# A change to a kernel

A Trainium2 kernel in Tile for eight cores. Each change is traced through the code before it is run; then its result is given, and at the end why.

## The inputs

From the reference program:

~~~python
D_MODEL = 2048
BATCH = 1
SEQ = 256
DEPTH = 2
N_MEM = 256
N_A_LAYERS = DEPTH // 2
N_B_LAYERS = DEPTH - N_A_LAYERS
GLA_HEADS = 4
GLA_DK = D_MODEL // 8
GLA_DV = 3 * D_MODEL // 16
GLA_QK_WIDTH = GLA_HEADS * GLA_DK
GLA_V_WIDTH = GLA_HEADS * GLA_DV
GLA_GATE_RANK = 16
GLA_GATE_TAU = 16.0
GLA_CHUNK = 64
FOX_HEADS = 12
FOX_HEAD_DIM = D_MODEL // 16
FOX_WIDTH = FOX_HEADS * FOX_HEAD_DIM
FOX_BLOCK = 128
MEM_HEADS = 4
MEM_HEAD_DIM = D_MODEL // 16
MEM_WIDTH = MEM_HEADS * MEM_HEAD_DIM
A_MIX_WIDTH = GLA_V_WIDTH + MEM_WIDTH
B_MIX_WIDTH = FOX_WIDTH + MEM_WIDTH
A_IN_WIDTH = 2 * GLA_QK_WIDTH + GLA_V_WIDTH + GLA_GATE_RANK + GLA_V_WIDTH + MEM_WIDTH
B_IN_WIDTH = FOX_WIDTH + MEM_WIDTH
FFN_HIDDEN = 11 * D_MODEL // 4
CONV_WIDTH = 3
EPS = 1e-6
kernel_name = 'hybrid_gla_fox_yoco_block'
_drawn_inputs = setup_float32
def setup_float32(seed: int = 0) -> dict:
    key = jax.random.key(0)
    ks = jax.random.split(key, 24)
    def nrm(k, shape, scale):
        return jax.random.normal(k, shape, jnp.float32) * scale
    out_scale = (2.0 * DEPTH) ** -0.5
    return {
        'x': nrm(ks[0], (BATCH, SEQ, D_MODEL), 1.0),
        'mem': nrm(ks[1], (BATCH, N_MEM, D_MODEL), 1.0),
        'norm_mix': 1.0 + nrm(ks[2], (DEPTH, D_MODEL), 0.02),
        'norm_ffn': 1.0 + nrm(ks[3], (DEPTH, D_MODEL), 0.02),
        'norm_mem': 1.0 + nrm(ks[4], (D_MODEL,), 0.02),
        'norm_final': 1.0 + nrm(ks[5], (D_MODEL,), 0.02),
        'mem_w_kv': nrm(ks[6], (DEPTH, D_MODEL, 2 * MEM_WIDTH), D_MODEL ** -0.5),
        'gla_w_in': nrm(ks[7], (N_A_LAYERS, D_MODEL, A_IN_WIDTH), D_MODEL ** -0.5),
        'gla_w_gate_up': nrm(ks[8], (N_A_LAYERS, GLA_GATE_RANK, GLA_QK_WIDTH), GLA_GATE_RANK ** -0.5),
        'gla_b_gate': 1.0 + nrm(ks[9], (N_A_LAYERS, GLA_QK_WIDTH), 0.5),
        'gla_norm': 1.0 + nrm(ks[10], (N_A_LAYERS, GLA_V_WIDTH), 0.02),
        'gla_w_out': nrm(ks[11], (N_A_LAYERS, A_MIX_WIDTH, D_MODEL), A_MIX_WIDTH ** -0.5 * out_scale),
        'fox_kv_norm': 1.0 + nrm(ks[12], (D_MODEL,), 0.02),
        'fox_w_kv': nrm(ks[13], (D_MODEL, 2 * FOX_WIDTH + FOX_HEADS), D_MODEL ** -0.5),
        'fox_b_f': 3.0 + nrm(ks[14], (FOX_HEADS,), 1.0),
        'fox_w_in': nrm(ks[15], (N_B_LAYERS, D_MODEL, B_IN_WIDTH), D_MODEL ** -0.5),
        'fox_w_out': nrm(ks[16], (N_B_LAYERS, B_MIX_WIDTH, D_MODEL), B_MIX_WIDTH ** -0.5 * out_scale),
        'ffn_w_up': nrm(ks[17], (DEPTH, D_MODEL, 2 * FFN_HIDDEN), D_MODEL ** -0.5),
        'ffn_conv_w': nrm(ks[18], (DEPTH, CONV_WIDTH, 2 * FFN_HIDDEN), CONV_WIDTH ** -0.5),
        'ffn_conv_b': nrm(ks[19], (DEPTH, 2 * FFN_HIDDEN), 0.01),
        'ffn_w_down': nrm(ks[20], (DEPTH, FFN_HIDDEN, D_MODEL), FFN_HIDDEN ** -0.5 * out_scale),
    }
def setup_float32(seed=0):
    import zlib
    import numpy as np
    out = dict(_drawn_inputs(seed))
    spreads = {}
    factors = {'norm_mix': 4.762,
     'norm_ffn': 4.94,
     'norm_mem': 8.0,
     'norm_final': 2.743,
     'gla_norm': 8.0,
     'fox_kv_norm': 8.0,
     'ffn_conv_b': 8.0}
    for name, (base, spread) in spreads.items():
        noise = np.random.default_rng([zlib.crc32(name.encode()), seed]).standard_normal(out[name].shape)
        drawn = base * np.exp(spread * noise) if base else spread * noise
        out[name] = __import__('jax').numpy.asarray(drawn.astype(out[name].dtype))
    for name, factor in factors.items():
        out[name] = (out[name] * factor).astype(out[name].dtype)
    return out
def setup_inputs():
    return {k: jnp.asarray(v).astype(jnp.bfloat16) for k, v in setup_float32(0).items()}
~~~

## The kernel

This version passes the check below. Parts that the changes do not touch are left out, as marked.

~~~python
import contextlib
import functools
import ml_dtypes
import numpy as np
import concourse.bass as bass
from concourse import mybir
BF = mybir.dt.bfloat16
HF = mybir.dt.float16
F32 = mybir.dt.float32
AF = mybir.ActivationFunctionType
OP = mybir.AluOpType
AX = mybir.AxisListType
# ... lines 13 to 58 left out
def kernel(tc, ins, outs):
# ... lines 60 to 65 left out
    V, S, T = nc.vector, nc.scalar, nc.tensor
# ... lines 67 to 71 left out
    with ctx:
        ctx.enter_context(tc.manual_schedule())
        sb = ctx.enter_context(tc.sbuf_pool(name="sb", bufs=1))
# ... lines 75 to 77 left out
        def mm(shape, dt=F32):
            return psm.tile(shape, dt, name="mm", tag="mm")
# ... lines 80 to 83 left out
        pending = []
        def hold(ins):
            pending.append(ins)
        def wload(out, in_, **kw):
            d = nc.sync.dma_start(out=out, in_=in_, **kw)
            while pending:
                tc.add_manual_dep(d.ins, pending.pop().ins.name, SYNC, reason="behind the exchange")
            n = depth[0]
            if len(chain) >= n:
                tc.add_manual_dep(d.ins, chain[-n].ins.name, SYNC, reason="throttle")
            chain.append(d)
            return d
# ... lines 96 to 104 left out
        for hb in range(2):
# ... lines 106 to 113 left out
        S.activation(out=warm[:], in_=warm[:], func=AF.Exp)
# ... lines 115 to 135 left out
        def small_loads2():
            G.dma_start(out=fl[:], in_=flags_d[bass.ds(gpid, 1), :, :].rearrange("o p f -> p (o f)"))
            G.dma_start(out=xsl[:], in_=ins["x"][0, :, bass.ds(gpid * 256, 256)].rearrange("(b p) c -> p b c", p=128))
            for l in range(2):
                for half in range(2):
                    G.dma_start(out=cwr[l * 4:l * 4 + 3, half, :],
                                in_=ins["ffn_conv_w"][l, :, bass.ds(gpid * 704 + half * 5632, 704)])
                    G.dma_start(out=cwr[l * 4 + 3:l * 4 + 4, half, :],
                                in_=ins["ffn_conv_b"][l:l + 1, bass.ds(gpid * 704 + half * 5632, 704)])
        def small_loads3():
            G.dma_start(out=bfox[:], in_=ins["fox_b_f"][bass.ds((gpid % 6) * 2, 2)].rearrange("(o c) -> o c", o=1), cond=gpid < 6)
# ... lines 147 to 149 left out
        def norm_a1(src, nm, tag, fin=True):
            xn = wp.tile([128, 2048], HF, name="xn" + nm, tag=tag)
            ssq = sb.tile([128, 2], F32, name="ssq", tag="ssq", bufs=2)
            S.activation(out=xn[:, 0:1024], in_=src[:, 0:1024], func=AF.Square, accum_out=ssq[:, 0:1])
            V.scalar_tensor_tensor(out=xn[:, 1024:2048], in0=src[:, 1024:2048], scalar=1.0, in1=src[:, 1024:2048],
                                   op0=OP.mult, op1=OP.mult, accum_out=ssq[:, 1:2])
            r = sb.tile([128, 1], F32, name="r" + nm, tag="rstd", bufs=4)
            if fin:
                norm_r(ssq, r)
            return xn, r, ssq
        def norm_r(ssq, r):
            tot = sb.tile([128, 1], F32, name="tot", tag="tot", bufs=2)
            V.scalar_tensor_tensor(out=tot[:], in0=ssq[:, 0:1], scalar=EPS * 2048.0, in1=ssq[:, 1:2], op0=OP.add, op1=OP.add)
            nc.gpsimd.tensor_tensor(out=r[:], in0=tot[:], in1=mhalf[:], op=OP.pow)
        def norm_a2(src, st):
            xn, r, _ = st
            V.tensor_scalar(out=xn[:], in0=src[:], scalar1=r[:], scalar2=2048.0 ** 0.5, op0=OP.mult, op1=OP.mult)
# ... lines 167 to 179 left out
        def warm_pe(n):
            pz = psm.tile([128, 512], F32, name="mm", tag="mm")
# ... lines 182 to 190 left out
        def load_cols(tile, c0, src, width, nsplit, **kw):
            n = 16 // nsplit
            for g in range(nsplit):
                wload(tile[:, g * n:(g + 1) * n, c0:c0 + width],
                      src[g * n * 128:(g + 1) * n * 128, :].rearrange("(k p) c -> p k c", p=128), **kw)
        w_in = ins["gla_w_in"]
        wvo = wp.tile([128, 2, 16, 272], BF, name="wvo", tag="wa")
        load_cols(wvo[:, 0], 0, w_in[0, :, 3584:3600], 16, 1)
        load_cols(wvo[:, 0], 16, w_in[0, :, bass.ds(pid * 192 + 2048, 256)], 256, 2)
        wq0 = wp.tile([128, 16, 256], BF, name="wq0", tag="wb")
        load_cols(wq0, 0, w_in[0, :, bass.ds(head * 256, 256)], 256, 2)
        wk0 = wp.tile([128, 16, 256], BF, name="wk0", tag="wc")
        mt = [sb.tile([128, 2048], BF, name=f"mt{hb}", tag=f"evm{hb}") for hb in range(2)]
        wload(mt[0][:], ins["mem"][0, 0:128, :])
        load_cols(wk0, 0, w_in[0, :, bass.ds(head * 256 + 1024, 256)], 256, 2)
        wload(mt[1][:], ins["mem"][0, 128:256, :])
        wm = wp.tile([128, 16, 320], BF, name="wm", tag="wm")
        wmq, wmkv = wm[:, :, 0:128], wm[:, :, 128:320]
        load_cols(wm, 0, w_in[0, :, bass.ds(head * 128 + 5136, 128)], 128, 2)
        load_cols(wm, 128, ins["mem_w_kv"][0, :, bass.ds(head * 128, 128)], 128, 2)
        load_cols(wm, 256, ins["mem_w_kv"][0, :, bass.ds(pid * 64 + 512, 64)], 64, 1)
        load_cols(wvo[:, 1], 0, w_in[0, :, bass.ds(pid * 192 + 3600, 256)], 256, 2)
        wo0 = wp.tile([128, 8, 2, 256], BF, name="wo0", tag="wd")
        gw = ins["gla_w_out"]
        for g in range(2):
            wload(wo0[:, g * 4:(g + 1) * 4, 0, :],
                  gw[0, g * 768:(g + 1) * 768, :].rearrange("(r q) c -> q r c", q=192)[0:128])
        wload(wo0[0:64, :, 1, :], gw[0, 0:1536, :].rearrange("(r q) c -> q r c", q=192)[128:192])
        wload(wo0[64:128, :, 1, :], gw[0, 1536:2048, :].rearrange("(r q) c -> q r c", q=64))
        CH = [(0, 384), (384, 320)]
        def load_up_jobs(l):
            up, jobs = {}, []
            n = 2 if l else 4
            for ch, (c0, w) in enumerate(CH):
                for part in range(2):
                    t = wp.tile([128, 16, w], BF, name=f"up{l}_{ch}{part}", tag=f"up{ch}{part}")
                    src = ins["ffn_w_up"][l, :, bass.ds(pid * 704 + part * 5632 + c0, w)]
                    for k in range(0, 16, n):
                        jobs.append((t[:, k:k + n, :], src[k * 128:(k + n) * 128, :].rearrange("(k p) c -> p k c", p=128)))
                    up[ch, part] = t
            return up, jobs
        def run_jobs(jobs, n):
            for _ in range(n):
# ... lines 234 to 248 stand in the diff
        V.tensor_copy(out=gM[:], in_=ps[:])
        gT = sb.tile([128, 64], F32, name="gT")
        g_mix0, g_mix1, g_mem, g_kv = gM[:, 0:16], gM[:, 16:32], gT[:, 0:16], gT[:, 16:32]
        g_ffn = [gT[:, 32:34], gT[:, 34:36]]
# ... lines 253 to 258 left out
        isfox, ismem, selp = fl[:, 0:1], fl[:, 1:2], fl[:, 2:10]
        g_kve = sb.tile([128, 16], F32, name="g_kve")
        maskl = sb.tile([128, 2, 256], BF, name="maskl")
        cw = sb.tile([128, 11, 8], F32, name="cw")
        def prep_conv():
# ... lines 264 to 270 left out
            V.tensor_scalar(out=cw[:, 5:10, :], in0=cw[:, 5:10, :], scalar1=0.5, scalar2=None, op0=OP.mult)
            V.tensor_scalar(out=cw[64:128, 10, :], in0=cw[64:128, 10, :], scalar1=0.5, scalar2=None, op0=OP.mult)
        def prep_flags():
            V.tensor_scalar(out=g_kve[:], in0=g_kv, scalar1=isfox, scalar2=ismem, op0=OP.mult, op1=OP.add)
        def prep_mask():
            V.tensor_scalar(out=maskl[:].rearrange("p b k -> p (b k)"), in0=caus, scalar1=isfox, scalar2=None, op0=OP.mult)
        def rstd(ss, n, name):
            r = sb.tile([128, 1], F32, name=name, tag="rstd", bufs=4)
            nc.gpsimd.tensor_scalar(out=r[:], in0=ss, scalar1=EPS * n, scalar2=None, op0=OP.add)
            nc.gpsimd.tensor_tensor(out=r[:], in0=r[:], in1=mhalf[:], op=OP.pow)
            return r
        def norm_b(xn, gain, dst, hb, gs=(0, 1, 2, 3), von=(0, 2)):
            for g in gs:
                ps = mm([128, 4, 128], HF)
# ... lines 285 to 287 left out
                if g in von:
                    V.tensor_tensor(out=dst[:, g * 4:(g + 1) * 4, hb * 128:(hb + 1) * 128], in0=ps[:],
                                    in1=gain[:, g * 4:(g + 1) * 4].unsqueeze(2).to_broadcast([128, 4, 128]), op=OP.mult)
                else:
                    for j in range(4):
# ... lines 293 to 299 stand in the diff
            for m in range(2):
                for b in range(2):
                    T.transpose(ps[:, m, b, :], xsl[:, b, m * 128:(m + 1) * 128], ident)
            V.tensor_copy(out=xs[:], in_=ps[:].rearrange("p m b t -> p m (b t)"))
        class Exchange:
# ... lines 305 to 316 left out
            def send(self, tag, src, **kw):
                ev = self.ev[tag]
                inc = self.cc.remote_dma_broadcast_einops(ev[:], src, remote_sem=self.sem[tag], **kw)
                self.cc.wait_inc(self.sem[tag], inc, acquire=[ev[:]])
                return ev
        def bcast(tag, src):
            return Exchange.cur.send(tag, src, repeat="R p f -> S p R f")
        def a2a(tag, src):
            return Exchange.cur.send(tag, src, rearrange="R p S f -> S p R f")
        ctx.callback(lambda: Exchange.cur.cm.__exit__(None, None, None))
        MX = [("m0", 256, HF), ("x0", 129, F32), ("m1", 256, HF), ("x1", 129, F32)]
        def softmax_a(ps):
# ... lines 329 to 332 left out
            S.activation(out=p[:], in_=ps, func=AF.Exp, bias=nmx[:], accum_out=sume[:])
            return p, sume
        def softmax_p(ps):
            return softmax_b(softmax_a(ps))
        def softmax_b(st):
            p, sume = st
            rs = sb.tile([128, 1], F32, name="rs", tag="rs", bufs=4)
            V.reciprocal(out=rs[:], in_=sume[:])
            V.tensor_scalar(out=p[:], in0=p[:], scalar1=rs[:], scalar2=None, op0=OP.mult)
            return p
        def softmax_t(p):
            pp = sm([128, 2, 128], HF)
            for b in range(2):
                T.transpose(pp[:, b, :], p[:, b * 128:(b + 1) * 128], identh[:])
# ... lines 347 to 353 stand in the diff
        gate = sb.tile([128, 2, 256], HF, name="gate", tag="g0")
        qg = sb.tile([128, 2, 256], HF, name="qg", tag="g1")
        kg = sb.tile([128, 2, 256], HF, name="kg", tag="g2")
        vg = sb.tile([128, 2, 192], HF, name="vg")
# ... lines 358 to 360 left out
        qE = [sb.tile([128, 2, 8, 128], HF, name=f"qE{h}", tag=f"Y{h}", bufs=1) for h in range(2)]
        scr = [wp.tile([128, 5120], HF, name=f"scr{h}", tag=f"up1{h}") for h in range(2)]
# ... lines 363 to 365 left out
        msgs = [sb.tile([128, 2, 128], HF, name=f"msg{h}", tag=f"msg{h}", bufs=1) for h in range(2)]
        def ts(hb):
            return slice(hb * 128, hb * 128 + 128)
        glr = sb.tile([128, 2, 16], HF, name="glr")
        def gla_vg(hb):
            p = mm([128, 208])
            for kt in range(16):
                T.matmul(p[:], lhsT=h0[:, kt, ts(hb)], rhs=wvo[:, 0, kt, 0:208], start=kt == 0, stop=kt == 15)
            V.tensor_copy(out=glr[:, hb, :], in_=p[:, 0:16])
            S.activation(out=vg[:, hb, :], in_=p[:, 16:208], func=AF.Copy)
        def gla_gate(fill):
            pg = sm([16, 256], HF)
            for hb in range(2):
                T.transpose(pg[:, ts(hb)], glr[:, hb, :], identh[:])
            glT = sb.tile([16, 256], HF, name="glT")
            V.tensor_copy(out=glT[:], in_=pg[:])
            gp = mm([128, 2, 256])
            for hb in range(2):
                T.matmul(gp[:, hb, :], lhsT=glT[:, ts(hb)], rhs=wgu[:], start=True, stop=False)
# ... lines 385 to 387 left out
            S.activation(out=ab[:], in_=gp[:], func=AF.Abs)
            S.activation(out=ab[:], in_=ab[:], func=AF.Exp, scale=-1.0)
            S.activation(out=ab[:], in_=ab[:], func=AF.Ln, bias=1.0)
            V.scalar_tensor_tensor(out=gate[:], in0=gp[:], scalar=0.0, in1=ab[:], op0=OP.min, op1=OP.subtract)
        def gla_qk(w, dst, scale, ms=(0, 1), act=(0,)):
            for m in ms:
                p = mm([128, 256])
                for kt in range(16):
                    T.matmul(p[:], lhsT=w[:, kt, m * 128:(m + 1) * 128], rhs=h0[:, kt, 0:256], start=kt == 0, stop=kt == 15)
                if m in act:
                    S.activation(out=dst[:, m, :], in_=p[:], func=AF.Copy, scale=scale)
                else:
                    V.tensor_scalar(out=dst[:, m, :], in0=p[:], scalar1=scale, scalar2=None, op0=OP.mult)
        def gla_exp(hb):
            E = Es[hb]
            for d in range(2):
                gd = gate[:, hb, d * 128:(d + 1) * 128]
                for half in range(2):
                    pe = mm([128, 512])
# ... lines 407 to 412 left out
                    S.activation(out=E[:, d, half * 4:half * 4 + 4, :], in_=pe[:].rearrange("p (l t) -> p l t", l=4), func=AF.Exp)
            return E
        def gla_qE(hb, E):
            nq = 8 if hb == 1 else 7
            for d in range(2):
                V.tensor_tensor(out=qE[hb][:, d, 0:nq, :], in0=E[:, d, 0:nq, :],
                                in1=qg[:, d:d + 1, ts(hb)].to_broadcast([128, nq, 128]), op=OP.mult)
        def gla_kE(hb, E):
            nk = 8 if hb == 0 else 7
            for d in range(2):
                V.tensor_tensor(out=kE[hb][:, d, 0:nk, :], in0=E[:, d, 0:nk, :],
                                in1=kg[:, d:d + 1, ts(hb)].to_broadcast([128, nk, 128]), op=OP.mult)
        def gla_att(hb):
            pas = []
            for half in range(2):
                pa = sm([128, 4, 128])
                for j in range(4):
                    L = half * 4 + j
                    for d in range(2):
                        if L < 7:
                            T.matmul(pa[:, j, :], lhsT=kE[hb][:, d, L, :], rhs=qE[hb][:, d, L, :], start=d == 0, stop=d == 1)
                        else:
                            T.matmul(pa[:, j, :], lhsT=kg[:, d, ts(hb)], rhs=qg[:, d, ts(hb)], start=d == 0, stop=d == 1)
                pas.append(pa)
            return pas
        def gla_mask(hb, pas):
            attm = attms[hb]
            for half in range(2):
                V.tensor_tensor(out=attm[:, half * 4:half * 4 + 4, :], in0=pas[half][:], in1=maskt[:, half * 4:half * 4 + 4, :], op=OP.mult)
            return attm
        kdT = sb.tile([128, 2, 128], HF, name="kdT")
        def gla_state_t():
            kd = mm([128, 2, 128], HF)
            for d in range(2):
                T.transpose(kd[:, d, :], kE[0][:, d, 7, :], identh[:])
            S.activation(out=kdT[:], in_=kd[:], func=AF.Copy)
        def gla_state():
            pst = mm([128, 2, 192])
            for d in range(2):
                T.matmul(pst[:, d, :], lhsT=kdT[:, d, :], rhs=vg[:, 0, :], start=True, stop=True)
            S.activation(out=state[:], in_=pst[:], func=AF.Copy)
        def gla_o(hb, attm):
            po = mm([128, 192])
            for L in range(8):
                T.matmul(po[:], lhsT=attm[:, L, :], rhs=vg[:, hb, :], start=L == 0, stop=(L == 7 and hb == 0))
            if hb == 1:
                for d in range(2):
                    T.matmul(po[:], lhsT=qE[1][:, d, 7, :], rhs=state[:, d, :], start=False, stop=d == 1)
            junk = sb.tile([128, 192], HF, name="ojunk", tag="ojunk", bufs=2)
            S.activation(out=junk[:], in_=po[:], func=AF.Square, accum_out=oss[:, hb:hb + 1])
            V.tensor_copy(out=osb[:, hb, :], in_=po[:])
        def gla_norm(ev):
            tmp8 = sb.tile([128, 2, 8], F32, name="tmp8")
            tot = sb.tile([128, 2], F32, name="otot")
            V.tensor_tensor(out=tmp8[:], in0=ev[:].rearrange("p r h -> p h r"), in1=selp.unsqueeze(1).to_broadcast([128, 2, 8]), op=OP.mult)
            V.tensor_reduce(out=tot[:], in_=tmp8[:], axis=AX.X, op=OP.add)
            r = sb.tile([128, 2], F32, name="ro")
            V.tensor_scalar(out=tot[:], in0=tot[:], scalar1=EPS * 384.0, scalar2=None, op0=OP.add)
            nc.gpsimd.tensor_tensor(out=r[:], in0=tot[:], in1=mhalf[:].to_broadcast([128, 2]), op=OP.pow)
            for hb in range(2):
                V.tensor_scalar(out=osb[:, hb, :], in0=osb[:, hb, :], scalar1=r[:, hb:hb + 1], scalar2=0.5 * 384.0 ** 0.5,
                                op0=OP.mult, op1=OP.mult)
        def gla_og(hb):
            p = mm([128, 192])
            for kt in range(16):
                T.matmul(p[:], lhsT=h0[:, kt, ts(hb)], rhs=wvo[:, 1, kt, 0:192], start=kt == 0, stop=kt == 15)
            th = sb.tile([128, 192], HF, name="th", tag="th", bufs=2)
            S.activation(out=th[:], in_=p[:], func=AF.Tanh, scale=0.5)
            V.scalar_tensor_tensor(out=sg[:, hb, :], in0=th[:], scalar=1.0, in1=p[:], op0=OP.add, op1=OP.mult)
        def gla_msg(hb):
            msg = msgs[hb]
            og = sb.tile([128, 192], HF, name="og", tag="og", bufs=2)
            V.tensor_tensor(out=og[:], in0=osb[:, hb, :], in1=sg[:, hb, :], op=OP.mult)
# ... lines 486 to 488 left out
            V.tensor_scalar(out=msg[:, 0, :], in0=pt[:, 0, :], scalar1=g_gn[:, 0:1], scalar2=None, op0=OP.mult)
            hold(V.tensor_scalar(out=msg[0:64, 1, :], in0=pt[0:64, 1, :], scalar1=g_gn[0:64, 1:2], scalar2=None, op0=OP.mult))
            return bcast(f"m{hb}", msg[:].rearrange("p m t -> p (m t)"))
        mqT = sb.tile([128, 256], HF, name="mqT")
        def mem_k():
            pk = mm([128, 256])
            for kt in range(16):
                T.matmul(pk[:], lhsT=wmkv[:, kt, 0:128], rhs=memT[:, kt, :], start=kt == 0, stop=kt == 15)
            S.activation(out=mkT[:], in_=pk[:], func=AF.Copy)
        def mem_v():
            for b in range(2):
                pv = mm([128, 64])
                for kt in range(16):
                    T.matmul(pv[:], lhsT=memT[:, kt, b * 128:(b + 1) * 128], rhs=wmkv[:, kt, 128:192], start=kt == 0, stop=kt == 15)
                S.activation(out=mv[:, b, :], in_=pv[:], func=AF.Copy)
        def mem_q():
            pq = mm([128, 256])
            for kt in range(16):
                T.matmul(pq[:], lhsT=wmq[:, kt, :], rhs=h0[:, kt, 0:256], start=kt == 0, stop=kt == 15)
            S.activation(out=mqT[:], in_=pq[:], func=AF.Copy, scale=128.0 ** -0.5)
        def mem_scores(hb):
            sc = mm([128, 256])
            T.matmul(sc[:], lhsT=mqT[:, ts(hb)], rhs=mkT[:], start=True, stop=True)
            return softmax_a(sc[:])
        def mem_pv(hb, ps):
            pT = softmax_t(ps[hb])
            po = sm([128, 128])
            for b in range(2):
                T.matmul(po[64:128, :], lhsT=mv[:, b, :], rhs=pT[:, b, :], start=b == 0, stop=b == 1)
            V.tensor_copy(out=msgs[hb][64:128, 1, :], in_=po[64:128, :])
        def fx1(hb, add, gain):
            cur = xs[:, :, ts(hb)]
            V.tensor_add(out=cur, in0=add, in1=cur)
            msgf = sb.tile([128, 129], F32, name="xmsg", tag=f"xmsg{hb}", bufs=1)
            msg = msgf[:].bitcast(HF)
            sq = sb.tile([128, 2, 128], BF, name="sq", tag="sq", bufs=2)
            S.activation(out=sq[:], in_=cur, func=AF.Square)
            if gain is None:
                V.tensor_copy(out=msg[:, 0:256].rearrange("p (m t) -> p m t", m=2), in_=cur)
            else:
# ... lines 529 to 542 stand in the diff
            V.tensor_reduce(out=tot[:], in_=ev[:, :, 128:129].rearrange("p r o -> p (r o)"), axis=AX.X, op=OP.add)
            r = sb.tile([128, 1], F32, name="rx", tag="rx", bufs=2)
            nc.gpsimd.tensor_tensor(out=r[:], in0=tot[:], in1=mhalf[:], op=OP.pow)
            return r
        def rc2(r):
            pr = sm([128, 128])
            T.matmul(pr[:], lhsT=r[:].to_broadcast([128, 128]), rhs=identf[:], start=True, stop=True)
            Rt = sb.tile([128, 1, 128], HF, name="R", tag="R", bufs=2)
            S.activation(out=Rt[:, 0, :], in_=pr[:], func=AF.Copy, scale=2048.0 ** 0.5)
            return Rt
        def scale_in(ev, Rt, dst, c0):
            for g in range(2):
                V.tensor_tensor(out=dst[:, g * 8:(g + 1) * 8, c0:c0 + 128].rearrange("p (r m) t -> p r m t", m=2),
                                in0=ev[:, g * 4:(g + 1) * 4, :].bitcast(HF)[:, :, 0:256].rearrange("p r (m t) -> p r m t", m=2),
                                in1=Rt[:].unsqueeze(1).to_broadcast([128, 4, 2, 128]), op=OP.mult)
        def out_proj(ev, wo):
            p = mm([128, 2, 128])
            for m in range(2):
                for r in range(8):
                    for kt in range(2):
                        T.matmul(p[:, m, :], lhsT=wo[:, r, kt, m * 128:(m + 1) * 128], rhs=ev[:, r, kt * 128:(kt + 1) * 128],
                                 start=(r == 0 and kt == 0), stop=(r == 7 and kt == 1))
            return p[:]
        upt = [None, None]
        hids = [sb.tile([128, 6, 128], HF, name=f"hid{h}") for h in range(2)]
        for h in range(2):
            V.memset(hids[h][64:128, 5, :], 0.0)
        def make_upt(l, up):
            t = sb.tile([128, 16, 128], BF, name="upt", tag="upt")
            for part in range(2):
                V.tensor_copy(out=t[:, :, part * 64:part * 64 + 64], in_=up[1, part][:, :, 256:320])
            upt[l] = t
        def ffn_up(hb, l, up, hF, hooks={}):
            hid = hids[hb]
            ya_ = [None]
            def finish(i, j, part, m, p):
                c = lambda tap: cw[:, m, l * 4 + tap:l * 4 + tap + 1]
                a = sb.tile([128, 128], HF, name="ca", tag="ca", bufs=3)
                S.activation(out=a[:], in_=p[:, 2:130], func=AF.Identity, scale=c(2), bias=c(3))
                b = sb.tile([128, 128], HF, name="cc", tag="cc", bufs=3)
                S.activation(out=b[:], in_=p[:, 1:129], func=AF.Copy, scale=c(1))
                y = sb.tile([128, 128], HF, name="cb", tag="cb", bufs=4)
                V.scalar_tensor_tensor(out=y[:], in0=p[:, 0:128], scalar=c(0), in1=a[:], op0=OP.mult, op1=OP.add)
# ... lines 586 to 598 left out
                if part == 1 or j == 5:
                    th = sb.tile([128, 128], HF, name="fth", tag="fth", bufs=2)
                    S.activation(out=th[0:n, :], in_=ya[0:n, :], func=AF.Tanh, scale=0.5)
                    V.scalar_tensor_tensor(out=th[0:n, :], in0=th[0:n, :], scalar=1.0, in1=ya[0:n, :], op0=OP.add, op1=OP.mult)
                    V.tensor_tensor(out=hid[0:n, j, :], in0=th[0:n, :], in1=yv_[0:n, :], op=OP.mult)
            post = None
            for i in range(11):
                j, part = (i // 2, i % 2) if i < 6 else (5, 0) if i == 6 else ((i - 1) // 2, (i - 1) % 2)
                m = j + 5 * part if j < 5 else 10
                p = mm([128, 130])
                for kt in range(16):
# ... lines 610 to 615 left out
                    T.matmul(p[:], lhsT=lw, rhs=hF[:, kt, hb * 128:hb * 128 + 130], start=kt == 0, stop=kt == 15)
                if post is not None:
                    post()
                post = functools.partial(finish, i, j, part, m, p)
                for f in hooks.get(i, ()):
                    f()
            post()
# ... lines 623 to 628 stand in the diff
                    o = g * 4 + q
                    for kt in ks:
                        T.matmul(pp[g][:, q, :], lhsT=dn[kt][:, o * 128:(o + 1) * 128], rhs=hid[:, kt, :], start=(kt == 0 and q == 0), stop=(kt == 4 and q == 3))
            def evac(g):
                src = pp[g][:].rearrange("p (s m) t -> p s (m t)", s=2)
                if g < 3:
                    if g == 1:
                        V.tensor_copy(out=Y[:, g * 2:g * 2 + 2, :], in_=src)
# ... lines 637 to 644 stand in the diff
            part(1, [0, 1, 2, 5])
            part(0, [3, 4])
            evac(0)
            part(1, [3, 4])
            evac(1)
# ... lines 650 to 655 stand in the diff
            V.tensor_add(out=t1[:], in0=ev[:, 0:4, :], in1=ev[:, 4:8, :])
            t2 = sb.tile([128, 2, 256], F32, name="t2", tag="t2", bufs=1)
            V.tensor_add(out=t2[:], in0=t1[:, 0:2, :], in1=t1[:, 2:4, :])
            t3 = sb.tile([128, 256], F32, name="t3", tag="t3", bufs=2)
# ... lines 660 to 666 stand in the diff
        norm_b(xa[0], g_mix0, h0, 0, von=(0, 2, 3))
        norm_b(xb[0], g_mix0, h0, 1, von=(0, 2))
        gla_vg(0)
        gla_vg(1)
# ... lines 671 to 680 left out
        norm_b(ma[0], g_mem, memT, 0, (0, 1), (0, 1))
        mb = norm_a1(mt[1], "m1", "up01", False)
# ... lines 683 to 696 left out
        norm_b(ma[0], g_mem, memT, 0, (2, 3), ())
# ... lines 698 to 701 left out
        norm_b(mb[0], g_mem, memT, 1, (0, 1), (1,))
        gla_o(0, at0)
        gla_o(1, at1)
        up0, jobs0 = load_up_jobs(0)
        run_jobs(jobs0, 10)
        evt = bcast("t", oss[:])
        norm_b(mb[0], g_mem, memT, 1, (2, 3), (3,))
# ... lines 709 to 713 left out
        sc = [softmax_b(sc[0]), softmax_b(sc[1])]
# ... lines 715 to 717 left out
        run_jobs(jobs0, 1)
        mem_pv(1, sc)
        ev1 = gla_msg(1)
        run_jobs(jobs0, 3)
        small_loads3()
        dn5.append(wp.tile([128, 2048], BF, name="dn5", tag="dn5"))
        nc.gpsimd.memset(dn5[0][64:128, :], 0.0)
# ... lines 725 to 735 stand in the diff
        wfl = wp.tile([128, 16, 2], BF, name="wfl", tag="wfl")
        wo1 = wp.tile([128, 8, 2, 256], BF, name="wo1", tag="wd")
        fkv = ins["fox_w_kv"]
        mkv = ins["mem_w_kv"]
        V.memset(wfl[:], 0.0)
        load_cols(wq1, 0, ins["fox_w_in"][0, :, :], 256, 4)
        for j, t in enumerate((wfk, wfv)):
# ... lines 743 to 751 stand in the diff
                                        in1=g[:, k0:k0 + 4].unsqueeze(2).to_broadcast([128, 4, 256]), op=OP.mult)
            return f
        def fold(t, g, kts, eng):
            def f():
                for kt in kts:
                    if eng == "v":
                        V.tensor_scalar(out=t[:, kt, :], in0=t[:, kt, :], scalar1=g[:, kt:kt + 1], scalar2=None, op0=OP.mult)
                    else:
                        S.activation(out=t[:, kt, :], in_=t[:, kt, :], func=AF.Copy, scale=g[:, kt:kt + 1])
            return f
        class Box:
            pass
        def rhooks(src, dst, c0):
            b = Box()
            def a():
                b.r = rc1(src())
            def c():
                b.R = rc2(b.r)
            def d():
                scale_in(src(), b.R, dst, c0)
            return [a, c, d]
        def rcv(ev, dst, c0):
            for f in rhooks(lambda: ev, dst, c0):
# ... lines 775 to 781 stand in the diff
            def c():
# ... lines 783 to 821 stand in the diff
        HL = []
        def l1_q(hb):
            for m in range(2):
                p = mm([128, 128])
# ... lines 826 to 840 stand in the diff
            for kt in range(16):
                T.matmul(pf[:], lhsT=h1[:, kt, ts(hb)], rhs=wfl[:, kt, :], start=kt == 0, stop=False)
            T.matmul(pf[:], lhsT=ones_row[:], rhs=bfox[:], start=False, stop=True)
            lf = sb.tile([128, 2], F32, name="lf", tag="lf", bufs=2)
            ll = sb.tile([128, 2], F32, name="ll", tag="ll", bufs=2)
            S.activation(out=lf[:], in_=pf[:], func=AF.Abs)
            V.tensor_scalar(out=ll[:], in0=pf[:], scalar1=0.0, scalar2=None, op0=OP.min)
            S.activation(out=lf[:], in_=lf[:], func=AF.Exp, scale=-1.0)
            S.activation(out=lf[:], in_=lf[:], func=AF.Ln, bias=1.0)
            LF[hb] = (lf, ll)
        def l1_fb(hb):
            lf, ll = LF[hb]
            V.tensor_sub(out=ll[:], in0=lf[:], in1=ll[:])
            V.tensor_scalar(out=ll[:], in0=ll[:], scalar1=isfox, scalar2=None, op0=OP.mult)
            hl = sb.tile([128, 2, 2, 128], HF, name="hl", tag="hl", bufs=2)
            lo = sb.tile([128, 2], F32, name="lo", tag="lo", bufs=2)
            V.tensor_copy(out=hl[:, 0, :, :], in_=ll[:].unsqueeze(2).to_broadcast([128, 2, 128]))
# ... lines 858 to 871 stand in the diff
            for sbk in range(hb + 1):
                for part in range(2):
                    T.matmul(sc[:], lhsT=HL[sbk][:, part, j, :], rhs=ut[:, sbk, :], start=False, stop=False)
            T.matmul(sc[:], lhsT=ident, rhs=maskl[:, hb, :], start=False, stop=True)
            return softmax_a(sc[:])
        def l1_pv(hb, j, p, msg):
            pT = softmax_t(p)
# ... lines 879 to 936 stand in the diff
            y = ysum(yv[hb])
            cur = xs[:, :, ts(hb)]
            V.tensor_add(out=cur, in0=y, in1=cur)
            sq = sb.tile([128, 2, 128], BF, name="sq", tag="sq", bufs=2)
            xg = sb.tile([128, 2, 128], HF, name="xg", tag="xg", bufs=2)
            S.activation(out=sq[:], in_=cur, func=AF.Square)
            for m in range(2):
                V.tensor_scalar(out=xg[:, m, :], in0=xs[:, m, ts(hb)], scalar1=g_fin[:, m:m + 1], scalar2=None, op0=OP.mult)
            oq[hb] = (sq, xg)
        def out2(hb):
            sq, xg = oq[hb]
            msgf = sb.tile([128, 129], F32, name="xmsg", tag=f"xmsg{hb}", bufs=1)
            msg = msgf[:].bitcast(HF)
# ... lines 950 to 955 left out
            V.tensor_copy(out=msg[:, 0:256], in_=pt[:].rearrange("p m t -> p (m t)"))
            V.tensor_scalar(out=msgf[:, 128:129], in0=pq[:], scalar1=EPS * 256.0, scalar2=None, op0=OP.add)
            fin_ev[hb] = bcast(f"x{hb}", msgf[:])
        def out3(hb):
            ev = fin_ev[hb]
            r = rc1(ev)
            ot = sb.tile([128, 8, 256], BF, name="ot", tag=f"Y{hb}", bufs=1)
            V.tensor_scalar(out=ot[:], in0=ev[:].bitcast(HF)[:, :, 0:256], scalar1=r[:], scalar2=2048.0 ** 0.5, op0=OP.mult, op1=OP.mult)
            nc.sync.dma_start(out=outs[0][0, ts(hb), :], in_=ot[:].rearrange("p r f -> p (r f)"))
        hid[1] = ffn_up(1, 1, up1, hF1, {4: [lambda: out1(0)], 8: [lambda: out2(0)]})
        yv[1] = ffn_down(1, dn1, hid[1], {1: [lambda: out3(0)]})
# ... lines 967 to 969 left out
~~~

## The check

Each version is built for the chip and then run in the instruction-level simulator with its race detector on. The run must end, and the outputs must be finite and agree with the reference within bounds. A version can fail by a data race, a semaphore race, a deadlock, NaN or inf, wrong values, a read of memory that it has not written, or a refusal by the build. The simulator fills memory that was never written with NaN and refuses most reads of bytes that still belong to an earlier tile. Tile gives a tile its slot at its first write; tiles of one tag take their slots in the order in which the code first writes them, while other ready work may be reordered; a deadlock over slots is found when the kernel is built.

## Change 1, to the kernel above

~~~diff
--- before.py
+++ after.py
@@ -234,15 +234,15 @@
                 wload(*jobs.pop(0))
         dn5 = []
         def load_dn(l):
-            dn = []
+            dn, jobs = [], []
             big = wp.tile([128, 4, 2048], BF, name=f"dnb{l}", tag="wa")
             for kt in range(6):
                 n = 128 if kt < 5 else 64
                 t = big[:, kt, :] if kt < 4 else dn5[0] if kt == 5 else wp.tile([128, 2048], BF, name=f"dn{l}_{kt}", tag=f"dn{kt}")
                 for hc in range(2):
-                    wload(t[0:n, hc * 1024:(hc + 1) * 1024], ins["ffn_w_down"][l, kt * 128:kt * 128 + n, hc * 1024:(hc + 1) * 1024])
+                    jobs.append((t[0:n, hc * 1024:(hc + 1) * 1024], ins["ffn_w_down"][l, kt * 128:kt * 128 + n, hc * 1024:(hc + 1) * 1024]))
                 dn.append(t)
-            return dn
+            return dn, jobs
         gM = sb.tile([128, 32], F32, name="gM")
         ps = sm([128, 32], BF)
         T.transpose(ps[:], rows[:], ident[0:32, 0:32])
@@ -293,7 +293,7 @@
                         kt = g * 4 + j
                         S.activation(out=dst[:, kt, hb * 128:(hb + 1) * 128], in_=ps[:, j, :], func=AF.Copy,
                                      scale=gain[:, kt:kt + 1])
-        h0 = sb.tile([128, 16, 258], HF, name="h0", tag="h", bufs=2)
+        h0 = sb.tile([128, 16, 258], HF, name="h0", tag="h", bufs=1)
         xs = sb.tile([128, 2, 256], F32, name="xs")
         def prep_xs():
             ps = sm([128, 2, 2, 128], BF)
@@ -347,7 +347,9 @@
             pT = sb.tile([128, 2, 128], HF, name="pT", tag="pT", bufs=2)
             V.tensor_copy(out=pT[:], in_=pp[:])
             return pT
-        memT = sb.tile([128, 16, 256], HF, name="memT")
+        hm = sb.tile([128, 2, 16, 256], HF, name="hm")
+        h1, memT = hm[:, 0], hm[:, 1]
+        sel = nc.tensor.partition_id() // 6
         state = sb.tile([128, 2, 192], HF, name="state")
         mkT = sb.tile([128, 256], HF, name="mkT")
         mv = sb.tile([128, 2, 64], HF, name="mv")
@@ -529,14 +531,13 @@
                 for m in range(2):
                     V.tensor_scalar(out=msg[:, m * 128:(m + 1) * 128], in0=xs[:, m, ts(hb)], scalar1=gain[:, m:m + 1], scalar2=None, op0=OP.mult)
             return msgf, sq
-        def fx2(hb, st, held=False):
+        def fx2(hb, st):
             msgf, sq = st
             pq = sm([128, 1])
             for m in range(2):
                 T.matmul(pq[:], lhsT=sq[:, m, :], rhs=ones_col[:], start=m == 0, stop=m == 1)
             last = V.tensor_scalar(out=msgf[:, 128:129], in0=pq[:], scalar1=EPS * 256.0, scalar2=None, op0=OP.add)
-            if held:
-                hold(last)
+            hold(last)
             return bcast(f"x{hb}", msgf[:])
         def rc1(ev):
             tot = sb.tile([128, 1], F32, name="xtot", tag="xtot", bufs=2)
@@ -623,6 +624,7 @@
             return hid
         def ffn_down(hb, dn, hid, hooks={}):
             Y = sb.tile([128, 8, 256], HF, name="Y", tag=f"Y{hb}", bufs=1)
+            hold_y = []
             pp = [mm([128, 4, 128]) for g in range(4)]
             def part(g, ks):
                 for q in range(4):
@@ -637,8 +639,8 @@
                     else:
                         S.activation(out=Y[:, g * 2:g * 2 + 2, :], in_=src, func=AF.Copy)
                 else:
-                    S.activation(out=Y[:, 6, :], in_=src[:, 0, :], func=AF.Copy)
-                    V.tensor_copy(out=Y[:, 7, :], in_=src[:, 1, :])
+                    hold_y.append(S.activation(out=Y[:, 6, :], in_=src[:, 0, :], func=AF.Copy))
+                    hold_y.append(V.tensor_copy(out=Y[:, 7, :], in_=src[:, 1, :]))
                 for f in hooks.get(g, ()):
                     f()
             part(0, [0, 1, 2, 5])
@@ -650,6 +652,7 @@
             for g in (2, 3):
                 part(g, [0, 1, 2, 5, 3, 4])
                 evac(g)
+            pending.extend(hold_y)
             return a2a(f"m{hb}", Y[:])
         def ysum(ev):
             t1 = sb.tile([128, 4, 256], HF, name="t1", tag="t1", bufs=1)
@@ -660,7 +663,7 @@
             V.tensor_add(out=t3[:], in0=t2[:, 0, :], in1=t2[:, 1, :])
             return t3[:].rearrange("p (m t) -> p m t", m=2)
         def new_hF(l):
-            hF = sb.tile([128, 16, 258], HF, name=f"hF{l}", tag="h", bufs=2)
+            hF = sb.tile([128, 16, 258], HF, name=f"hF{l}", tag="h", bufs=1)
             V.memset(hF[:, :, 0:2], 0.0)
             return hF
         small_loads()
@@ -725,11 +728,12 @@
         prep_xs()
         prep_conv()
         f0 = fx1(0, out_proj(ev0, wo0), g_ffn[0])
-        evx = [fx2(0, f0, True), None]
+        evx = [fx2(0, f0), None]
         run_jobs(jobs0, 2)
         f1 = fx1(1, out_proj(ev1, wo0), g_ffn[0])
         depth[0] = 3
-        dn0 = load_dn(0)
+        dn0, jobsd = load_dn(0)
+        run_jobs(jobsd, 12)
         wq1 = wp.tile([128, 16, 256], BF, name="wq1", tag="wm")
         wfk = wp.tile([128, 16, 256], BF, name="wfk", tag="wb")
         wfv = wp.tile([128, 16, 256], BF, name="wfv", tag="wc")
@@ -743,9 +747,10 @@
             load_cols(t, 0, fkv[:, bass.ds((pid % 6) * 256 + j * 1536, 256)], 256, 2, cond=pid < 6)
             load_cols(t, 0, mkv[1, :, bass.ds((pid % 2) * 256 + j * 512, 256)], 256, 2, cond=pid >= 6)
         wload(wfl[:], fkv[:, bass.ds((pid % 6) * 2 + 3072, 2)].rearrange("(k p) c -> p k c", p=128), cond=pid < 6)
+        jobs1 = []
         for g in range(4):
-            wload(wo1[:, g * 2:(g + 1) * 2, :, :],
-                  ins["fox_w_out"][0, g * 512:(g + 1) * 512, :].rearrange("(r m p) c -> p r m c", m=2, p=128))
+            jobs1.append((wo1[:, g * 2:(g + 1) * 2, :, :],
+                          ins["fox_w_out"][0, g * 512:(g + 1) * 512, :].rearrange("(r m p) c -> p r m c", m=2, p=128)))
         def pfold(t, g, k0):
             def f():
                 nc.gpsimd.tensor_tensor(out=t[:, k0:k0 + 4, :], in0=t[:, k0:k0 + 4, :],
@@ -775,7 +780,7 @@
                 f()
         xn = [None, None]
         yv = [None, None]
-        def fhooks(hb, gain):
+        def fhooks(hb, gain, after):
             b = Box()
             def a():
                 b.y = ysum(yv[hb])
@@ -783,39 +788,39 @@
                 b.st = fx1(hb, b.y, gain)
             def d():
                 xn[hb] = fx2(hb, b.st)
+                after()
             return [a, c, d]
         hF = new_hF(0)
         rcv(evx[0], hF, 2)
         evx[1] = fx2(1, f1)
+        pending.clear()
         rh = rhooks(lambda: evx[1], hF, 130)
-        def memsel():
-            V.tensor_scalar(out=memT[:].rearrange("p k t -> p (k t)"), in0=memT[:].rearrange("p k t -> p (k t)"),
-                            scalar1=ismem, scalar2=None, op0=OP.mult)
-        hid = [ffn_up(0, 0, up0, hF, {1: [lambda: make_upt(0, up0)], 4: [rh[0]], 6: [rh[1]], 7: [rh[2]], 10: [memsel]}), None]
+        hid = [ffn_up(0, 0, up0, hF, {1: [lambda: make_upt(0, up0)], 4: [rh[0]], 6: [rh[1]], 7: [rh[2]]}), None]
         Exchange("s1", MX)
         for w, g, n in ((wq1, g_mix1, 16), (wfk, g_kve, 8)):
             for k0 in range(0, n, 4):
                 pfold(w, g, k0)()
         hooks = {g: [fold(wfv, g_kve, [4 * g, 4 * g + 1], "s"), fold(wfv, g_kve, [4 * g + 2, 4 * g + 3], "v")] for g in range(4)}
         yv[0] = ffn_down(0, dn0, hid[0], hooks)
+        run_jobs(jobs1, 4)
         for k0 in (8, 12):
             pfold(wfk, g_kve, k0)()
-        h1 = sb.tile([128, 16, 258], HF, name="h1", tag="h", bufs=2)
-        hk = memT
-        def mkhk(q):
-            def f():
-                k = slice(q * 4, q * 4 + 4)
-                V.scalar_tensor_tensor(out=hk[:, k, ts(0)], in0=h1[:, k, ts(0)], scalar=isfox, in1=memT[:, k, ts(0)], op0=OP.mult, op1=OP.add)
-            return f
-        fh = fhooks(0, None)
+        up1 = [None]
+        def load_up1():
+            u, j = load_up_jobs(1)
+            up1[0] = u
+            jobs1.extend(j)
+            run_jobs(jobs1, 12)
+        fh = fhooks(0, None, load_up1)
         rh = rhooks(lambda: xn[0], h1, 0)
-        hooks = {4: [fh[0]], 5: [fh[1]], 8: [fh[2]]}
+        def late_prep():
+            prep_mask()
+            V.tensor_tensor(out=wfl[:], in0=wfl[:], in1=g_kve[:].unsqueeze(2).to_broadcast([128, 16, 2]), op=OP.mult)
+        hooks = {4: [fh[0]], 6: [fh[1]], 7: [fh[2]], 9: [late_prep]}
         hid[1] = ffn_up(1, 0, up0, hF, hooks)
-        hooks = {2: [rh[0]], 3: [rh[1], rh[2], mkhk(0), mkhk(1), mkhk(2), mkhk(3)]}
+        hooks = {2: [rh[0]], 3: [rh[1], rh[2]]}
         yv[1] = ffn_down(1, dn0, hid[1], hooks)
-        up1, jobs1 = load_up_jobs(1)
-        run_jobs(jobs1, 32)
-        dn1 = load_dn(1)
+        run_jobs(jobs1, 11)
         qT = sb.tile([128, 2, 256], HF, name="qT", tag="g0")
         kT = sb.tile([128, 2, 256], HF, name="kT", tag="g1")
         vv = sb.tile([128, 2, 256], HF, name="vv", tag="g2")
@@ -826,15 +831,14 @@
                 for kt in range(16):
                     T.matmul(p[:], lhsT=wq1[:, kt, m * 128:(m + 1) * 128], rhs=h1[:, kt, ts(hb)], start=kt == 0, stop=kt == 15)
                 S.activation(out=qT[:, m, ts(hb)], in_=p[:], func=AF.Copy, scale=128.0 ** -0.5)
-        def l1_k(hb, src, fin):
+        def kvcols(kt, hb):
+            return hm[:, bass.ds(sel, 1), kt, ts(hb)].rearrange("p o t -> p (o t)")
+        def l1_k(hb):
             for m in range(2):
                 p = mm([128, 128])
                 for kt in range(16):
-                    T.matmul(p[:], lhsT=wfk[:, kt, m * 128:(m + 1) * 128], rhs=src[:, kt, ts(hb)], start=kt == 0, stop=kt == 15)
-                if fin:
-                    V.scalar_tensor_tensor(out=kT[:, m, ts(hb)], in0=p[:], scalar=isfox, in1=kT[:, m, ts(hb)], op0=OP.mult, op1=OP.add)
-                else:
-                    S.activation(out=kT[:, m, ts(hb)], in_=p[:], func=AF.Copy)
+                    T.matmul(p[:], lhsT=wfk[:, kt, m * 128:(m + 1) * 128], rhs=kvcols(kt, hb), start=kt == 0, stop=kt == 15)
+                S.activation(out=kT[:, m, ts(hb)], in_=p[:], func=AF.Copy)
         LF = [None, None]
         def l1_fa(hb):
             pf = sm([128, 2])
@@ -858,14 +862,11 @@
             V.tensor_sub(out=lo[:], in0=ll[:], in1=hl[:, 0, :, 0])
             V.tensor_copy(out=hl[:, 1, :, :], in_=lo[:].unsqueeze(2).to_broadcast([128, 2, 128]))
             HL.append(hl)
-        def l1_v(hb, src, fin):
+        def l1_v(hb):
             p = mm([128, 256])
             for kt in range(16):
-                T.matmul(p[:], lhsT=src[:, kt, ts(hb)], rhs=wfv[:, kt, :], start=kt == 0, stop=kt == 15)
-            if fin:
-                V.scalar_tensor_tensor(out=vv[:, hb, :], in0=p[:], scalar=isfox, in1=vv[:, hb, :], op0=OP.mult, op1=OP.add)
-            else:
-                S.activation(out=vv[:, hb, :], in_=p[:], func=AF.Copy)
+                T.matmul(p[:], lhsT=kvcols(kt, hb), rhs=wfv[:, kt, :], start=kt == 0, stop=kt == 15)
+            S.activation(out=vv[:, hb, :], in_=p[:], func=AF.Copy)
         def l1_sc(hb, j):
             sc = mm([128, 256])
             T.matmul(sc[:], lhsT=qT[:, j, ts(hb)], rhs=kT[:, j, :], start=True, stop=False)
@@ -879,58 +880,61 @@
             po = sm([128, 128])
             for b in range(2):
                 T.matmul(po[:], lhsT=vv[:, b, j * 128:(j + 1) * 128], rhs=pT[:, b, :], start=b == 0, stop=b == 1)
-            V.tensor_copy(out=msg[:, j, :], in_=po[:])
+            hold(V.tensor_copy(out=msg[:, j, :], in_=po[:]))
         hF1 = new_hF(1)
         HF1 = [hF1]
         msg1 = [sb.tile([128, 2, 128], HF, name="msg", tag=f"msg{hb}", bufs=1) for hb in range(2)]
-        prep_mask()
-        V.tensor_tensor(out=wfl[:], in0=wfl[:], in1=g_kve[:].unsqueeze(2).to_broadcast([128, 16, 2]), op=OP.mult)
-        fh = fhooks(1, None)
+        up1 = up1[0]
+        fh = fhooks(1, None, lambda: run_jobs(jobs1, 9))
         rh = rhooks(lambda: xn[1], h1, 128)
         l1_fa(0)
         l1_q(0)
         l1_fb(0)
-        l1_k(0, hk, False)
+        l1_k(0)
         fh[0]()
-        l1_v(0, hk, False)
+        pA = [l1_sc(0, 0), l1_sc(0, 1)]
         fh[1]()
-        l1_k(1, memT, False)
+        pA = [softmax_b(pA[0]), softmax_b(pA[1])]
+        l1_v(0)
         fh[2]()
         Exchange("s0", MX, {"x1": "Y1"})
-        pA = [l1_sc(0, 0), l1_sc(0, 1)]
-        pA = [softmax_b(pA[0]), softmax_b(pA[1])]
-        l1_v(1, memT, False)
         l1_pv(0, 0, pA[0], msg1[0])
         l1_pv(0, 1, pA[1], msg1[0])
         evm = [bcast("m0", msg1[0][:].rearrange("p m t -> p (m t)")), None]
-        make_upt(1, up1)
+        dn1, jobsd = load_dn(1)
+        run_jobs(jobsd, 5)
+        rh[0]()
+        po0 = out_proj(evm[0], wo1)
+        rh[1]()
+        rh[2]()
+        f0 = fx1(0, po0, g_ffn[1])
+        l1_fa(1)
+        evx[0] = fx2(0, f0)
+        run_jobs(jobsd, 7)
+        l1_q(1)
+        l1_k(1)
+        l1_fb(1)
+        pB = [l1_sc(1, 0), l1_sc(1, 1)]
+        l1_v(1)
+        pB = [softmax_b(pB[0]), softmax_b(pB[1])]
+        l1_pv(1, 0, pB[0], msg1[1])
+        l1_pv(1, 1, pB[1], msg1[1])
+        evm[1] = bcast("m1", msg1[1][:].rearrange("p m t -> p (m t)"))
+        rh = rhooks(lambda: evx[0], HF1[0], 2)
         rh[0]()
         rh[1]()
         rh[2]()
-        l1_fa(1)
-        l1_q(1)
-        l1_k(1, h1, True)
-        l1_fb(1)
-        pB = [l1_sc(1, 0), l1_sc(1, 1)]
-        l1_v(1, h1, True)
-        pB = [softmax_b(pB[0]), softmax_b(pB[1])]
-        f0 = fx1(0, out_proj(evm[0], wo1), g_ffn[1])
-        l1_pv(1, 0, pB[0], msg1[1])
-        l1_pv(1, 1, pB[1], msg1[1])
-        evm[1] = bcast("m1", msg1[1][:].rearrange("p m t -> p (m t)"))
-        evx[0] = fx2(0, f0)
-        rh = rhooks(lambda: evx[0], HF1[0], 2)
-        po1 = out_proj(evm[1], wo1)
-        rh[0]()
-        rh[1]()
-        rh[2]()
-        f1 = fx1(1, po1, g_ffn[1])
+        st1 = Box()
+        def proj1():
+            st1.po = out_proj(evm[1], wo1)
+        def upd1():
+            st1.f = fx1(1, st1.po, g_ffn[1])
         def send_x1():
-            evx[1] = fx2(1, f1)
+            evx[1] = fx2(1, st1.f)
         rh = rhooks(lambda: evx[1], hF1, 130)
-        hid[0] = ffn_up(0, 1, up1, hF1, {1: [send_x1], 6: [rh[0]], 8: [rh[1]], 9: [rh[2]]})
+        hid[0] = ffn_up(0, 1, up1, hF1, {1: [lambda: make_upt(1, up1)], 4: [proj1], 5: [upd1], 6: [send_x1]})
         Exchange("s1", MX)
-        yv[0] = ffn_down(0, dn1, hid[0])
+        yv[0] = ffn_down(0, dn1, hid[0], {0: [rh[0]], 2: [rh[1], rh[2]]})
         fin_ev = [None, None]
         oq = [None, None]
         def out1(hb):
~~~

### Trace

1. The hunks in order.
   - `load_dn` returns `dn, jobs`, 12 jobs; tags `wa`, `dn4`, `dn5`.
   - `h0`: tag `h` goes from 2 bufs to 1.
   - `memT` becomes `hm[:, 1]` and `h1` becomes `hm[:, 0]`; `sel = partition_id() // 6`.
   - `fx2` always holds its last instruction.
   - `ffn_down` adds `hold_y` to `pending`.
   - `new_hF`: tag `h`, 1 buf.
   - `dn0` runs its jobs at once; the `wo1` loads are deferred through `jobs1`.
   - `fhooks` takes `after`. `memsel`, `mkhk` and the 258-wide `h1` are gone. The layer-1 up loads are split.
   - `l1_k` and `l1_v` lose `src, fin` and read `kvcols`.
   - The layer-1 attention sequence is reordered, and the x1 path moves into FFN hooks.

2. Job counts. `load_up_jobs(1)` has n = 2, so 8 jobs per tile and 4 tiles, 32 jobs. The runs are 12 in `load_up1`, 11 after `yv[1]`, and 9 in the second `after`: 32. The `wo1` jobs are 4, and `run_jobs(jobs1, 4)` empties them before the 32 are appended. `load_dn` gives 6 × 2 = 12 jobs; `dn0` runs 12, `dn1` runs 5 + 7. The counts match, so no weight tile stays partly loaded.

3. Does `load_up1`, called in hook 7 of `ffn_up(1, 0, up0, ...)`, take a slot that `up0` still needs? The first 12 jobs fill tile (0,0) with 8 and half of (0,1). For i < 6, j runs 0 to 2, which are the three 128-column blocks of chunk 0 (384 columns). From i = 7, j is 3 or 4, in chunk 1. i = 6 is the 64-column remainder, for which `make_upt` copied columns 256:320 of chunk 1. After i = 7's matmuls, chunk 0 has no later reader in that call. The (1,x) tiles are first loaded after `yv[1]`, when chunk 1 is done. No cycle follows from these lines.

4. Tag `h` with one slot. `h0` is read by the GLA and memory projections, all traced before `hF = new_hF(0)`. `hF1 = new_hF(1)` is written after `ffn_up(1, 0, ...)`, the last reader of `hF`. `h1` no longer needs this tag. The three lifetimes follow one another. Space: `hm` is 2·16·256·2 = 16384 bytes against 8192 for `memT`, and tag `h` falls from 2 × 8256 to 8256. The net is −64 bytes.

5. `kvcols`. `hm[:, bass.ds(sel, 1), kt, ts(hb)]` has one partition dim and a 128-element run, and `sel` is 0 for cores 0–5 and 1 for 6 and 7. The element offset is along the free dimension, so dim 0 stays the partition dim, as the Trainium skill's SBUF page requires of a compute operand. The values agree with the old blend: `isfox` cores take `h1`, `ismem` cores take `memT`. For hb = 0, `h1` columns 0:128 come from `rh` in hooks 2 and 3 of `ffn_down(1, dn0, ...)`, before `l1_k(0)`; `memT` was filled in layer 0. The new operand itself has its bytes.

6. The other operand of attention is what `l1_k` writes. The new body writes `kT[:, m, ts(hb)]` for its own hb only, and `l1_v` writes `vv[:, hb, :]`. Layer-1 order in the new code:
   - `l1_fa(0)`, `l1_q(0)`, `l1_fb(0)`
   - `l1_k(0)`: writes `kT[:, 0:2, 0:128]`
   - `fh[0]()`
   - `pA = [l1_sc(0, 0), l1_sc(0, 1)]`
   - `fh[1]()`, the softmaxes, `l1_v(0)`: writes `vv[:, 0, :]`
   - `fh[2]()`, then `l1_pv(0, ...)`
   - only later `l1_k(1)` and `l1_v(1)`.

7. Which columns does `l1_sc(0, 0)` read? Its first line is `T.matmul(sc[:], lhsT=qT[:, j, ts(hb)], rhs=kT[:, j, :], start=True, stop=False)`, with `sc = mm([128, 256])`. The rhs is all 256 key columns. At that point columns 128:256 of `kT[:, 0, :]` have no writer. Might another line fill them? `kT = sb.tile([128, 2, 256], HF, name="kT", tag="g1")` is created just above. The definitions between it and the call are all printed, and the only writes to `kT` are in `l1_k`. No memset touches it.

8. The removed block shows what used to fill them: `l1_k(1, memT, False)` between `fh[1]()` and `fh[2]()`, ahead of the scores, wrote `kT[:, m, 128:256]` from `memT`, and the later `l1_k(1, h1, True)` blended the fox part in. `l1_v(1, memT, False)` did the same for `vv[:, 1, :]` before `l1_pv(0, ...)`. Both calls are gone with no substitute at that place.

9. Does the mask save it? `T.matmul(sc[:], lhsT=ident, rhs=maskl[:, hb, :], ...)` is added in PSUM after the key product, so it does not prevent the operand read; a NaN product plus a mask stays NaN. On cores 6 and 7 `maskl` is scaled by `isfox` = 0, so there the upper 128 memory keys count in full and would be needed.

10. What do those bytes hold? Tag `g1` held `qg` in layer 0, and `kT` takes the slot at its first write, `l1_k(0)`. Columns 128:256 of the new tile hold leftovers of `qg`, which the simulator refuses to have read. Could `l1_k(1)` be moved ahead? It is traced after the read, so it is ordered behind it as a write after a read. Also, for fox cores its source `h1[:, :, 128:256]` comes from `xn[1]`, sent only in `fh[2]()`. The read is premature on every schedule.

11. The same fault recurs in `l1_pv(0, j, ...)`: `for b in range(2)` reads `vv[:, b, ...]` for b = 1 while only b = 0 is written. Tag `g2` held `kg`. It is met after the score matmul.

12. Remaining places. `evx[1]` is now received in hooks of `ffn_down(0, dn1, ...)`, after `Exchange("s1", MX)`; the columns 130:258 it fills in `hF1` are read only by `ffn_up(1, 1, ...)`, since hb = 0 reads 0:130. The `Exchange` constructor is left out, so its slot handling cannot be followed further. `hold` only adds dependencies on instructions already traced, which cannot close a cycle by themselves. `late_prep` runs before `l1_fa(0)` reads `wfl`.

13. Weighing. The job split, the single `h` slot and `kvcols` hold. The first certain fault is `l1_sc(0, 0)` reading `kT[:, 0, 128:256]` before any write under that name, followed by `vv[:, 1, :]`. Wrong values on cores 6 and 7 would come only after that. The forecast is a refused read of another tile's leftover data.

Verdict before the run: it reads memory that it has not written, or goes out of bounds (chance of passing: 3 in 100).

### Result

The version read memory that it had not written, or went out of bounds.

~~~text
concourse.bass_interp.WorkerFailure: Worker process crashed during simulation: 4 (exit code 1), 5 (exit code 1), 6 (exit code 1)
Worker 4 raised RuntimeError: Attempt to read data for sbuf tensor kT_1902 (id: 226) accessed memory that's potentially conflicting with
- qg_222 (line 357, id: 52)
(The other workers' errors are in this exception's `raised`, and on stderr.)
~~~

## Trying a fix

Steps 7 to 11 found it: worker 4's kT_1902 is the kT read in l1_sc(0, 0), and qg_222 is the tag g1 predecessor. A repair must fill kT[:, :, 128:256] and vv[:, 1, :] early from memT, because fox h1 arrives later.

~~~diff
--- before.py
+++ after.py
@@ -834,10 +834,14 @@
         def kvcols(kt, hb):
             return hm[:, bass.ds(sel, 1), kt, ts(hb)].rearrange("p o t -> p (o t)")
-        def l1_k(hb):
+        def l1_k(hb, early=False):
             for m in range(2):
                 p = mm([128, 128])
                 for kt in range(16):
-                    T.matmul(p[:], lhsT=wfk[:, kt, m * 128:(m + 1) * 128], rhs=kvcols(kt, hb), start=kt == 0, stop=kt == 15)
-                S.activation(out=kT[:, m, ts(hb)], in_=p[:], func=AF.Copy)
+                    T.matmul(p[:], lhsT=wfk[:, kt, m * 128:(m + 1) * 128], rhs=memT[:, kt, ts(hb)] if early else kvcols(kt, hb),
+                             start=kt == 0, stop=kt == 15)
+                if early:
+                    V.tensor_scalar(out=kT[:, m, ts(hb)], in0=p[:], scalar1=ismem, scalar2=None, op0=OP.mult)
+                else:
+                    S.activation(out=kT[:, m, ts(hb)], in_=p[:], func=AF.Copy)
         LF = [None, None]
         def l1_fa(hb):
@@ -863,9 +867,12 @@
             V.tensor_copy(out=hl[:, 1, :, :], in_=lo[:].unsqueeze(2).to_broadcast([128, 2, 128]))
             HL.append(hl)
-        def l1_v(hb):
+        def l1_v(hb, early=False):
             p = mm([128, 256])
             for kt in range(16):
-                T.matmul(p[:], lhsT=kvcols(kt, hb), rhs=wfv[:, kt, :], start=kt == 0, stop=kt == 15)
-            S.activation(out=vv[:, hb, :], in_=p[:], func=AF.Copy)
+                T.matmul(p[:], lhsT=memT[:, kt, ts(hb)] if early else kvcols(kt, hb), rhs=wfv[:, kt, :], start=kt == 0, stop=kt == 15)
+            if early:
+                V.tensor_scalar(out=vv[:, hb, :], in0=p[:], scalar1=ismem, scalar2=None, op0=OP.mult)
+            else:
+                S.activation(out=vv[:, hb, :], in_=p[:], func=AF.Copy)
         def l1_sc(hb, j):
             sc = mm([128, 256])
@@ -892,4 +899,5 @@
         l1_fb(0)
         l1_k(0)
+        l1_k(1, True)
         fh[0]()
         pA = [l1_sc(0, 0), l1_sc(0, 1)]
@@ -897,4 +905,5 @@
         pA = [softmax_b(pA[0]), softmax_b(pA[1])]
         l1_v(0)
+        l1_v(1, True)
         fh[2]()
         Exchange("s0", MX, {"x1": "Y1"})
~~~

Both operands are now complete before the first half's attention. Cores 6 and 7 get real memory keys and values; fox cores get zeros, as the removed blend gave them, and the later l1_k(1) and l1_v(1) overwrite those. No SBUF is added and each new PSUM tile is evacuated at once. The remaining risk lies in the hidden Exchange constructor and the moved x1 path, which the first fault may have masked. Chance of passing: 77 in 100.

The patched version passed the check.

The pass confirms that filling `kT[:, :, 128:256]` and `vv[:, 1, :]` before their first readers removes the refused read; the two fills were not tested apart, and the patched version was not run on a chip. This is a cure: cores 6 and 7 get the real memory keys and values. The early fill is not the only possible repair, as "must" above suggests: tracing the first half's scores after `l1_k(1)` and its `l1_pv` calls after `l1_v(1)` would also define the columns first, but would give up the change's order; that was not run. It gives back part of the change, the early `memT` projections, whose results `l1_k(1)` and `l1_v(1)` write again later.

## Why change 1 failed

The checker refuses most reads of bytes that still belong to an earlier tile, as it did this one. A tile's first write gives it the whole slot but defines only the columns written. Before the change, `l1_k(1, memT, False)` and `l1_v(1, memT, False)` defined the second half ahead of its readers.

A chip would give wrong results too (inferred, not run): on cores 6 and 7 `maskl` is scaled by `isfox`, taken as 0 there, so the first 128 queries would attend to old `qg` and `kg` data in place of the upper 128 memory slots.

The trace in hindsight. The forecast was right, and by the real cause. Steps 6 and 7 decided it: the writer covers 128 columns, the reader 256.

Step 3 recounts correctly: 12 jobs are the 8 of tile (0,0) and 4 of the 8 of tile (0,1), and i = 6 is the 64-column remainder that `make_upt` copied.

The message confirms step 10's owner of the bytes. The printed message does not reach step 11's `vv` read, because worker 4 stopped at `kT`; the patched version answers that read with `l1_v(1, True)`. Steps 3 and 12 rested partly on left-out lines, the `lw` selection and the `Exchange` constructor; the patched version keeps both and passes, which settles them for the simulator only.

To carry over. When a change narrows or moves the calls that fill a tile, compare the columns written by that point with the columns the first reader names; a mask added after a product does not excuse reading unwritten operand columns.
